# A change to a kernel

A Trainium2 kernel in raw Bass. Each change is traced through the code before it is run; then its result is given, and at the end why.

## The inputs

From the reference program:

~~~python
D_MODEL = 1024
BATCH = 1
SEQ = 256
DEPTH = 2
N_A = DEPTH // 2
N_B = DEPTH - N_A
Q_BLOCK = 128
RMS_EPS = 1e-6
FOX_HEADS = 16
FOX_HEAD_DIM = D_MODEL // FOX_HEADS
FOX_WIDTH = FOX_HEADS * FOX_HEAD_DIM
MLA_HEADS = 16
MLA_NOPE = 64
MLA_ROPE = 32
MLA_V = 64
KV_RANK = 4 * MLA_V
Q_RANK = 12 * MLA_V
ROPE_THETA = 10000.0
D_FF = ((8 * D_MODEL // 3 + 255) // 256) * 256
DEPTH_2 = 1
CHUNK = 64
N_MEM = 256
EPS = 1e-6
SB_HEADS = 8
SB_HEAD_DIM = 64
SB_WIDTH = SB_HEADS * SB_HEAD_DIM
SB_Q_BLOCK = 128
GDN_HEADS = 4
GDN_HEAD_DIM = 128
GDN_WIDTH = GDN_HEADS * GDN_HEAD_DIM
CONV_WIDTH = 4
X_HEADS = 4
X_HEAD_DIM = D_MODEL // X_HEADS
PEER_HEADS = 8
PEER_KEYS = 128
PEER_EXPERTS = PEER_KEYS * PEER_KEYS
PEER_TOPK = 16
PEER_QDIM = 256
PEER_TOKEN_BLOCK = 128
IN_SPLIT_SIZES = (SB_WIDTH, SB_WIDTH, SB_WIDTH, GDN_WIDTH, GDN_WIDTH, GDN_WIDTH, GDN_WIDTH,
                  GDN_HEADS, GDN_HEADS, D_MODEL, D_MODEL)
_drawn_inputs = setup_inputs
def setup_inputs(seed=0):
    out = dict(first_inputs(seed))
    for name, value in second_inputs(seed + 1).items():
        if name != "x":
            out[name + "_2"] = value
    return out
def setup_inputs(seed=0):
    import zlib
    import numpy as np
    out = dict(_drawn_inputs(seed))
    spreads = {}
    factors = {'kv_norm': 4.293,
     'ckv_norm': 3.917,
     'cq_norm': 5.163,
     'gdn_norm_g_2': 4.373,
     'g_cross_2': 6.994,
     'g_mem_2': 6.084,
     'g_final_2': 8.03,
     'g_peer_2': 8.0}
    for name, (base, spread) in spreads.items():
        noise = np.random.default_rng([zlib.crc32(name.encode()), seed]).standard_normal(out[name].shape)
        drawn = base * np.exp(spread * noise) if base else spread * noise
        out[name] = __import__('jax').numpy.asarray(drawn.astype(out[name].dtype))
    for name, factor in factors.items():
        out[name] = (out[name] * factor).astype(out[name].dtype)
    return out
~~~

## The kernel

This version passes the check below. Parts that the changes do not touch are left out, as marked.

~~~python
from contextlib import ExitStack, contextmanager
import numpy as np
import concourse.bass as bass
from concourse import mybir
F32, F32R, U32, I32 = mybir.dt.float32, mybir.dt.float32r, mybir.dt.uint32, mybir.dt.int32
ALU, ACT = mybir.AluOpType, mybir.ActivationFunctionType
AX = mybir.AxisListType.X
ds = bass.ds
P = 128
NT = 2
S = NT * P
D = 1024
KC = D // P
DFF = 2816
FB = DFF // P
EPS = 1e-6
# ... lines 17 to 21 left out
TOPK, PH = 16, 8
# ... lines 23 to 36 left out
NCONST = _at
# ... lines 38 to 72 left out
    def add(self, sem, n=1):
        if self.i is None:
            self.base[sem] = self.base.get(sem, 0) + n
        else:
            self.local[sem] = self.local.get(sem, 0) + n
# ... lines 78 to 81 left out
    def next(self, sem, n=1):
        self.add(sem, n)
        return self.due(sem)
# ... lines 85 to 96 left out
def program(nc, a, out, per_iter):
    with ExitStack() as ctx:
# ... lines 99 to 101 left out
        def sem(name):
            if name not in sems:
                sems[name] = ctx.enter_context(nc.semaphore(name))
            return sems[name]
        ctx.enter_context(nc.allow_non_contiguous_dma(reason="small columns and weight blocks"))
        arena_at = -(-nc.sbuf_base // 32) * 32
        AR = sb("AR", [P, 18200])
        ARH = nc.alloc_sbuf_tensor_at("ARH", [P, 17408], F32R, offset=arena_at)
        ps = ctx.enter_context(nc.psum_tensor("ps", [P, 8, 512], F32))
        CT = sb("CT", [P, NCONST])
        SLOT = [sb(f"SLOT{s}", [P, 4096]) for s in range(4)]
        H = sb("H", [P, NT, D])
        XS = sb("XS", [P, NT, D])
        XT = sb("XT", [P, KC, S])
        XT2 = sb("XT2", [P, KC, S])
        V = sb("V", [P, NT, D])
        OT = sb("OT", [P, KC, S])
        ROWG = sb("ROWG", [P, D])
        GCOL = sb("GCOL", [P, P])
        WF = sb("WF", [P, KC, 16])
        SS = sb("SS", [P, 16])
        RS = sb("RS", [P, 16])
# ... lines 124 to 128 left out
        IDENT = const("ident")
        def arena(off, *shape, parts=P):
            n = int(np.prod(shape))
            v = AR[0:parts, off:off + n]
            assert off + n <= 18200, (off, n)
            if len(shape) == 1:
                return v
            names = "abcde"[:len(shape)]
            return v.rearrange(f"p ({' '.join(names)}) -> p {' '.join(names)}", **{m: k for m, k in zip(names, shape)})
        def halves(off, *shape):
            return view(ARH[:, off:off + int(np.prod(shape))], *shape)
        def view(x, *shape):
            names = "abcde"[:len(shape)]
            return x.rearrange(f"p ({' '.join(names)}) -> p {' '.join(names)}", **{m: k for m, k in zip(names, shape)})
# ... lines 143 to 166 left out
        DG = arena(17920, NT, P)
# ... lines 168 to 182 left out
        VN, OI = view(ROWG[:], NT, 512), V[:, :, 0:512]
        GT = (view(XT2[:].rearrange("p a b -> p (a b)"), NT, D), XS)
        MG = arena(4096, NT, D)
        MEM = arena(8192, NT, D)
        ONX = arena(4096, NT, XD)
        QP = arena(0, 2, S)
        SC, SCR = arena(768, NT, 2, P), arena(1280, NT, 2, P)
        TV, TIF = arena(1792, NT, 2, 16), arena(1920, NT, 2, 16)
        CAND, CANDR = arena(1984, NT, 256), arena(2496, NT, 256)
        BV, PAF, PBF = arena(3008, NT, 16), arena(3104, NT, 16), arena(3136, NT, 16)
        OH = arena(3300, NT, 256)
        GX, AX_, NB = arena(4000, NT, TOPK), arena(4032, NT, TOPK), arena(4064, NT)
        GS, GR = arena(4068, NT), arena(4072, NT)
        DOT, AV = arena(4080, NT, TOPK), arena(4112, NT, TOPK)
# ... lines 197 to 205 stand in the diff
        SMALL = sb("SMALL", [P, 128])
        GSM, AEXP, GDNG = SMALL[:, 0:8], SMALL[:, 8:12], SMALL[:, 12:13]
        GZ, GL, GG = (view(SMALL[:, 16 + 8 * n_:24 + 8 * n_], NT, 4) for n_ in range(3))
        RAW, EX = SMALL[:, 40:72], SMALL[:, 72:104]
        PSCR = sb("PSCR", [P, 16])
        ASCR = sb("ASCR", [P, 64])
        POSI = sb("POSI", [P, S], I32)
        full = {r: [sem(f"full_{r}{b}") for b in range(8)] for r in "va"}
        free = {r: [sem(f"free_{r}{b}") for b in range(8)] for r in "va"}
        here = [sem(f"slot_here{s}") for s in range(4)]
# ... lines 216 to 219 left out
        def inner(x, n):
            shape = list(x.shape)
            names = "abc"[:len(shape) - 1]
            lhs = " ".join(names[:-1]) + f" ({names[-1]} o)"
            return x.rearrange(f"p {lhs} -> p {' '.join(names)} o", o=1).to_broadcast(shape + [n])
# ... lines 225 to 228 left out
        def u_row(j):
            return PAIR[j][:, 0:D]
        def v_row(j):
            return PAIR[j][:, D:2 * D]
        g_at = dict(attn0=0, attn1=8, ffn0=16, ffn1=24, kv=32, ckv=40, cq=42, mix=48, cross=56, mem=64, peer=72, conv=80)
        def gcol(name, k, n):
            o = g_at[name] + k
            return GCOL[:, o:o + n]
# ... lines 237 to 254 left out
        def _(sp):
# ... lines 256 to 261 left out
            def slot(s, *shape):
                return view(SLOT[s][:, 0:int(np.prod(shape))], *shape)
            def row_gain(src):
                sp.wait_ge(sem("rowg_used"), T.due(sem("rowg_used")))
                sp.dma_start(ROWG[:], src.to_broadcast([P, D])).then_inc(sem("rowg_here"), 16)
                T.add(sem("rowg_used"))
# ... lines 268 to 283 left out
            sp.dma_start(IDENT, a["consts"][:, 0:P]).then_inc(sem("ident_here"), 16)
            sp.dma_start(H[:], x_in).then_inc(sem("x_here"), 16)
            for name, src in GAINS:
                r0 = g_at[name]
                sp.dma_start(SLOT[0][r0:r0 + src.shape[0], 0:P], src).then_inc(here[0], 16)
# ... lines 289 to 292 left out
            sp.dma_start(CT[:, P:], a["consts"][:, P:]).then_inc(sem("const_here"), 16)
# ... lines 294 to 349 left out
            for t in range(NT):
                sp.wait_ge(sem("result"), t + 1)
                sp.dma_start(y[:, t, :], H[:, t, :]).then_inc(sem("out_done"), 16)
            sp.wait_ge(sem("out_done"), 16 * NT)
        @block.tensor
        def _(pe):
            T = Tally(pe, "pe", per_iter)
            pending = []
            def first(ins):
                if pending:
                    ins.then_inc(pending.pop(0), 1)
            def take(*banks):
                for b in banks:
                    pe.wait_ge(free["v"][b], T.due(free["v"][b]))
                    pe.wait_ge(free["a"][b], T.due(free["a"][b]))
            evacuated = take
            def release(s):
                pending.append(used[s])
# ... lines 368 to 371 left out
            def group(outp, pairs):
                pairs = list(pairs)
                for n_, (l, r) in enumerate(pairs):
                    m = pe.matmul(outp, l, r, start=(n_ == 0), stop=(n_ == len(pairs) - 1))
                    if n_ < len(pairs) - 1:
                        first(m)
                return m
            def tr(outp, src):
                return pe.transpose(outp, src, IDENT)
            def slot(s, *shape):
                return view(SLOT[s][:, 0:int(np.prod(shape))], *shape)
# ... lines 383 to 392 left out
            def turned(src, n_chunks, banks=(0, 1, 2, 3)):
                pe.wait_ge(sem("xs_ready"), T.next(sem("xs_ready")))
# ... lines 395 to 404 left out
            def norm_t():
                turned(H, KC)
                evacuated(0, 1, 2, 3)
            def cols(X, t, k):
                return X[:, k, t * P:(t + 1) * P]
            def row_tile(s, banks, X, n=512, reader="v"):
                pe.wait_ge(here[s], T.next(here[s], 16))
                w = slot(s, KC, n)
                for t in range(NT):
                    take(banks[t])
                    group(ps[:, banks[t], 0:n], ((cols(X, t, k), w[:, k, :]) for k in range(KC))).then_inc(full[reader][banks[t]], 1)
# ... lines 416 to 421 left out
            def out_begin(ready):
                pe.wait_ge(here[2], T.next(here[2], 16))
# ... lines 424 to 427 left out
            def out_end(ready, bank):
                evacuated(bank)
                for t in range(NT):
                    for k in range(ready, KC):
                        m = pe.matmul(ps[:, 6 + t, :], cols(OT, t, k), slot(2, KC, 512)[:, k, :], start=False, stop=(k == KC - 1))
                    m.then_inc(full["v"][6 + t], 1)
                    T.add(free["v"][6 + t])
                release(2)
                row_tile(3, (2, 3), OT)
# ... lines 437 to 725 left out
            pe.wait_ge(here[3], T.next(here[3], 16))
# ... lines 727 to 733 left out
            for n_, s_ in ((1, 2), (2, 3)):
                pe.wait_ge(here[s_], T.next(here[s_], 16))
# ... lines 736 to 738 left out
            pe.wait_ge(here[0], T.next(here[0], 16))
# ... lines 740 to 746 left out
            def gate_part(n_, b, ks=range(KC)):
                c, t = n_ // 2, n_ % 2
                s_ = 3 - c % 2
                if ks[0] == 0:
                    if t == 0:
                        pe.wait_ge(here[s_], T.next(here[s_], 16))
# ... lines 753 to 831 left out
            def up_part(n_, ks):
                c, t = n_ // 2, n_ % 2
                if n_ == 0 and ks[0] == 0:
                    pe.wait_ge(here[0], T.next(here[0], 16))
# ... lines 836 to 862 left out
            pe.wait_ge(here[1], T.next(here[1], 16))
            for c in range(2):
                for t in range(NT):
                    b = 4 + 2 * c + t
                    take(b)
                    group(ps[:, b, :], ((cols(OT, t, 4 + k), slot(1, 4, D)[:, k, c * 512:(c + 1) * 512]) for k in range(4))).then_inc(full["v"][b], 1)
# ... lines 869 to 879 left out
            def cross_proj():
                for s_, X in ((0, XT), (1, XT2)):
                    pe.wait_ge(here[s_], T.next(here[s_], 16))
# ... lines 883 to 896 left out
            def cross_attend(i, turn_before=True):
# ... lines 898 to 910 left out
                for t in range(NT):
                    m = group(ps[:, 4, t * XD:(t + 1) * XD], ((PT[:, 0, (2 * t + k) * P:(2 * t + k + 1) * P], V[:, k, ds(i * XD, XD)]) for k in range(2)))
                m.then_inc(full["v"][4], 1)
                T.add(free["v"][4])
            def cross_turn():
                evacuated(4)
# ... lines 917 to 923 left out
            evacuated(4, 5, 6, 7)
            flush()
            assert not pending
# ... lines 927 to 929 left out
            assert not pending
            with T.loop("cross", 2) as i:
                cross_scores()
                cross_proj()
                cross_attend(i + 1)
                assert not pending
            cross_scores()
            evacuated(5)
# ... lines 938 to 945 stand in the diff
                take(4 + q)
                group(ps[:, 4 + q, 0:S], ((PW[:, q, k, :], XT[:, k, :]) for k in range(KC))).then_inc(full["a"][4 + q], 1)
                T.add(free["a"][4 + q])
            def match():
                release(0)
                pe.wait_ge(here[1], T.next(here[1], 16))
                evacuated(4, 5)
                take(7)
                for n_ in range(4):
                    t, q = n_ // 2, n_ % 2
                    m = pe.matmul(ps[:, 7, n_ * P:(n_ + 1) * P], QP[:, q, t * P:(t + 1) * P], SUBK[:, q, :], start=True, stop=True)
                    if n_ < 3:
                        first(m)
                m.then_inc(full["v"][7], 1)
                T.add(free["v"][7])
                release(1)
            def mix_v(t, g):
                for j in range(4 * g, 4 * g + 4):
                    pe.wait_ge(sem("diag_ready"), T.next(sem("diag_ready")))
                    for c in range(2):
                        m = pe.matmul(ps[:, 2 * t + c, :], DIAG[:, j, :], v_row(j)[:, c * 512:(c + 1) * 512], start=False, stop=False)
# ... lines 967 to 975 stand in the diff
            assert not pending
            with T.loop("peer", PH - 1) as i:
                query(0)
                mix_v(0, 0)
                query(1)
                mix_v(0, 1)
                match()
# ... lines 983 to 986 left out
                assert not pending
            for t in range(NT):
                for g in range(4):
                    mix_v(t, g)
                for b in (2 * t, 2 * t + 1):
                    pe.matmul(ps[:, b, 0:1], const("zero"), XT[:, 0, 0:1], start=False, stop=True).then_inc(full["v"][b], 1)
                    T.add(free["v"][b])
        @block.scalar
        def _(act):
# ... lines 996 to 998 left out
            def signal(name):
                spare.append(len(spare) % 64)
                act.copy(ASCR[:, spare[-1]:spare[-1] + 1], CT[:, 0:1]).then_inc(sem(name) if isinstance(name, str) else name, 1)
            def root(n=NT):
                act.wait_ge(sem("rms_ready"), T.next(sem("rms_ready")))
                act.activation(RS[:, 0:n], RS[:, 0:n], ACT.Sqrt).then_inc(sem("rstd_ready"), 1)
# ... lines 1005 to 1016 left out
            def turned_probs():
                for hh in range(2):
                    act.wait_ge(full["a"][3 + hh], T.next(full["a"][3 + hh]))
                    act.copy(PT[:, hh, 0:384], ps[:, 3 + hh, 0:384]).then_inc(free["a"][3 + hh], 1)
            def ot_copy(i, b=2):
                act.wait_ge(full["a"][b], T.next(full["a"][b]))
                act.copy(OT[:, ds(i, 1), :].rearrange("p o s -> p (o s)"), ps[:, b, 0:S]).then_inc(free["a"][b], 1)
            def qk_copy(scale):
                act.wait_ge(full["a"][0], T.next(full["a"][0]))
                act.mul(QT[:, 0, :], ps[:, 0, 0:S], scale)
                act.copy(KT[:, 0, :], ps[:, 0, S:2 * S]).then_inc(free["a"][0], 1)
            def high_gu(b):
                act.wait_ge(raw_here[b], T.next(raw_here[b], 32))
                act.copy(WGU[:, b, 0].rearrange("p g k n -> p (g k n)"), SLOT[b][:, 0:2 * KC * P]).then_inc(sem("high_ready"), 1)
            def high_dn(b):
                act.wait_ge(raw_here[2 + b], T.next(raw_here[2 + b], 16))
                act.wait_ge(sem(f"dn_used{b}"), T.due(sem(f"dn_used{b}")))
                act.copy(WDN[:, b, 0, :], SLOT[2 + b][:, 0:D]).then_inc(sem("high_ready"), 1)
# ... lines 1035 to 1038 left out
            def ffn(l):
# ... lines 1040 to 1042 left out
                for g in range(4):
                    act.wait_ge(sem("xt_ready"), T.next(sem("xt_ready")))
                    act.copy(XH[:, 0, 2 * g:2 * g + 2, :], XT[:, 2 * g:2 * g + 2, :]).then_inc(sem("high_ready"), 1)
# ... lines 1046 to 1061 left out
            def fox_copy(h):
# ... lines 1063 to 1069 left out
                act.copy(KT[64:P, 1, :], ps[64:P, 6, 0:S]).then_inc(free["a"][6], 1)
# ... lines 1071 to 1092 left out
            act.copy(KRT[0:96, :], ps[0:96, 4, 0:S]).then_inc(free["a"][4], 1)
            for t in range(NT):
                act.wait_ge(full["a"][t], T.next(full["a"][t]))
                act.copy(KVA[:, t, 0:KVR], ps[:, t, 0:KVR]).then_inc(free["a"][t], 1)
# ... lines 1097 to 1099 left out
            for t in range(NT):
                for c in range(2):
                    b = (2, 3, 6, 7)[2 * t + c]
                    act.wait_ge(full["a"][b], T.next(full["a"][b]))
                    act.copy(KVA[:, t, 384 * c:384 * c + 384], ps[:, b, 0:384]).then_inc(free["a"][b], 1)
            signal("kva_ready")
            root()
            def mla_copy():
                act.wait_ge(full["a"][0], T.next(full["a"][0]))
                act.copy(QRAW[0:96, :, :], view(ps[0:96, 0, :], 2, S)).then_inc(free["a"][0], 1)
                act.wait_ge(full["a"][6], T.next(full["a"][6]))
                act.copy(KT[0:64, :, :], view(ps[0:64, 6, :], 2, S)).then_inc(free["a"][6], 1)
# ... lines 1112 to 1156 left out
            for n_, b in enumerate((0, 7, 2, 3, 4, 5)):
                act.wait_ge(full["a"][b], T.next(full["a"][b]))
                act.copy(PRE[:, 2 * n_:2 * n_ + 2, CONV - 1:], view(ps[:, b, :], 2, S)).then_inc(free["a"][b], 1)
# ... lines 1160 to 1166 left out
            for t in range(NT):
                act.wait_ge(full["a"][6 + t], T.next(full["a"][6 + t]))
                act.activation(V[:, t, 512:], ps[:, 6 + t, :], ACT.Silu).then_inc(free["a"][6 + t], 1)
            act.wait_ge(sem("rnorm_ready"), T.next(sem("rnorm_ready")))
            act.activation(SQ[:], SQ[:], ACT.Sqrt).then_inc(sem("sqrt_ready"), 1)
# ... lines 1172 to 1181 left out
            for t in range(NT):
                act.wait_ge(full["a"][4 + t], T.next(full["a"][4 + t]))
                act.copy(AT[:, t, :], ps[:, 4 + t, :]).then_inc(free["a"][4 + t], 1)
            signal("at_ready")
            gate_out(3, 1)
            for t in range(NT):
                act.wait_ge(full["a"][6 + t], T.next(full["a"][6 + t]))
                act.copy(QKT[:, t, :], ps[:, 6 + t, :]).then_inc(free["a"][6 + t], 1)
            for lev in range(1, 6):
                for t in range(NT):
                    act.wait_ge(full["a"][t], T.next(full["a"][t]))
                    act.copy(PP[:, t, :], ps[:, t, :]).then_inc(free["a"][t], 1)
# ... lines 1194 to 1196 left out
            for t in range(NT):
                act.wait_ge(full["a"][2 + t], T.next(full["a"][2 + t]))
                act.copy(WT[:, t, :], ps[:, 2 + t, :]).then_inc(free["a"][2 + t], 1)
            root(8)
            gate_out(7, 2)
            signal("gt_ready")
            root()
            root()
            def cross_copy():
# ... lines 1206 to 1208 left out
                act.copy(KT[:], view(ps[:, 6, :], 2, S)).then_inc(free["a"][6], 1)
            def cross_turned():
                act.wait_ge(full["a"][3], T.next(full["a"][3]))
                act.copy(PT[:, 0, :], ps[:, 3, :]).then_inc(free["a"][3], 1)
            def cross_out(i):
                act.wait_ge(full["a"][5], T.next(full["a"][5]))
                act.copy(OT[:, ds(i * 2, 2), :], view(ps[:, 5, :], 2, S)).then_inc(free["a"][5], 1)
# ... lines 1216 to 1221 left out
            with T.loop("cross", 2) as i:
                cross_probs()
                cross_copy()
                cross_turned()
                cross_out(i)
            cross_probs()
# ... lines 1228 to 1234 stand in the diff
            def gate_exp(t):
                act.wait_ge(sem("best_ready"), T.next(sem("best_ready")))
                act.activation(GX[:, t, :], BV[:, t, :], ACT.Exp, bias=NB[:, t:t + 1], accum_out=GS[:, t:t + 1]).then_inc(sem("gate_exp"), 1)
            def gelu(t, g):
                act.wait_ge(sem("dots_ready"), T.next(sem("dots_ready")))
                act.activation(AX_[:, t, 4 * g:4 * g + 4], DOT[:, t, 4 * g:4 * g + 4], ACT.Gelu).then_inc(sem("gelu_ready"), 1)
            def diagonals(t, g):
                act.wait_ge(sem("av_ready"), T.next(sem("av_ready")))
                for j in range(4 * g, 4 * g + 4):
                    act.activation(DIAG[:, j, :], IDENT, ACT.Copy, scale=AV[:, t, j:j + 1]).then_inc(sem("diag_ready"), 1)
            def weigh(t, between=None, after=1):
                for g in range(4):
                    gelu(t, g)
# ... lines 1248 to 1256 stand in the diff
                weigh(0, between=lambda: query_copy(1), after=2)
# ... lines 1258 to 1266 stand in the diff
        @block.gpsimd
        def _(pool):
            T = Tally(pool, "pool", per_iter)
            pool.memset(QT[64:P, 0, :], 0.0)
            pool.memset(QT[0:64, 1, :], 0.0)
# ... lines 1272 to 1285 stand in the diff
            chain = sem("dve_chain")
            TT, TS, STT = dve.tensor_tensor, dve.tensor_scalar, dve.scalar_tensor_tensor
            def settled(*banks):
                for b in banks:
                    dve.wait_ge(free["v"][b], T.due(free["v"][b]))
            def rstd(width, n):
                TS(RS[:, 0:n], SS[:, 0:n], 1.0 / width, EPS, ALU.mult, ALU.add).then_inc(chain, 1)
                dve.wait_ge(chain, T.next(chain))
                dve.reciprocal(RS[:, 0:n], RS[:, 0:n]).then_inc(sem("rms_ready"), 1)
                dve.wait_ge(sem("rstd_ready"), T.next(sem("rstd_ready")))
            spare = []
            def signal(name):
                spare.append(34 + len(spare) % 24)
                dve.tensor_copy(SM[:, spare[-1]:spare[-1] + 1], SM[:, 33:34]).then_inc(sem(name), 1)
            def root_mean(src, w, squared=False):
                if squared:
                    m = TT(SS[:, 0:NT], SS[:, 10:10 + NT], SS[:, 10 + NT:10 + 2 * NT], ALU.add)
                else:
                    for t in range(NT):
                        m = STT(XS[:, t, 0:w], src[:, t, 0:w], 1.0, src[:, t, 0:w], ALU.mult, ALU.mult, accum_out=SS[:, t:t + 1])
# ... lines 1306 to 1308 left out
            def scaled(src, w, squared=False):
                root_mean(src, w, squared)
                for t in range(NT):
                    m = TS(DG[:, t, :], IDENT, RS[:, t:t + 1], None, ALU.mult)
                return m
            def gained_rows(dst):
                for t in range(NT):
                    m = STT(dst[:, t, :], H[:, t, :], RS[:, t:t + 1], ROWG[:], ALU.mult, ALU.mult)
                return m
            def gained(X, name, n_chunks, banks=(0, 1, 2, 3), X2=None, name2=None):
                for g in range(n_chunks // 2):
# ... lines 1320 to 1324 left out
                    TT(X[:, 2 * g:2 * g + 2, :], src, inner(gcol(name, 2 * g, 2), S), ALU.mult).then_inc(free["v"][b], 1)
                    T.add(free["v"][b])
            def norm(name, X=None, X2=None, name2=None, src=None, squared=True):
                scaled(H if src is None else src, D, squared).then_inc(sem("xs_ready"), 1)
                gained(XT if X is None else X, name, KC, X2=X2, name2=name2)
            def values(banks_of):
                for c in range(2):
                    for t in range(NT):
                        b = banks_of(c, t)
                        dve.wait_ge(full["v"][b], T.next(full["v"][b]))
                        dve.tensor_copy(V[:, t, c * 512:(c + 1) * 512], ps[:, b, :]).then_inc(free["v"][b], 1)
                        T.add(free["v"][b])
            def residual(banks_of=lambda c, t: 2 * c + t, order=None):
                for c in range(2):
                    for t in range(NT):
                        b = banks_of(c, t)
                        dve.wait_ge(full["v"][b], T.next(full["v"][b]))
                        half = H[:, t, c * 512:(c + 1) * 512]
                        TT(half, half, ps[:, b, :], ALU.add).then_inc(free["v"][b], 1)
                        T.add(free["v"][b])
                        settled(b)
                        m = STT(XS[:, t, c * 512:(c + 1) * 512], half, 1.0, half, ALU.mult, ALU.mult, accum_out=SS[:, 10 + NT * c + t:11 + NT * c + t])
                m.then_inc(chain, 1)
                dve.wait_ge(chain, T.next(chain))
# ... lines 1349 to 1354 left out
            def attend_tail(i):
                for hh in range(2):
                    dve.wait_ge(sem("probs_ready"), T.next(sem("probs_ready")))
                dve.reciprocal(SM[:, 16:24], SM[:, 8:16]).then_inc(chain, 1)
# ... lines 1359 to 1372 left out
            def low_dn(b):
                dve.wait_ge(sem("high_ready"), T.next(sem("high_ready")))
                low(WDN[:, b, 1, :], SLOT[2 + b][:, 0:D], WDN[:, b, 0, :]).then_inc(used[2 + b], 1)
# ... lines 1376 to 1388 left out
            def ffn(l):
                scaled(H, D, squared=True).then_inc(sem("xs_ready"), 1)
                for g in range(4):
                    dve.wait_ge(full["v"][g], T.next(full["v"][g]))
                    TT(XT[:, 2 * g:2 * g + 2, :], view(ps[:, g, :], 2, S), inner(gcol(f"ffn{l}", 2 * g, 2), S), ALU.mult).then_inc(free["v"][g], 1)
# ... lines 1394 to 1419 left out
            scaled(H, D).then_inc(sem("xs_ready"), 1)
# ... lines 1421 to 1432 left out
            STT(LF[:], LF[:], 0.0, LF2[:], ALU.min, ALU.subtract).then_inc(chain, 1)
# ... lines 1434 to 1439 left out
            TS(CUMT[:], ps[0:16, 5, 0:S], -1.0, None, ALU.mult).then_inc(free["v"][5], 1)
# ... lines 1441 to 1444 left out
            def fox_scores(i):
                for hh in range(2):
                    dve.wait_ge(full["v"][1 + hh], T.next(full["v"][1 + hh]))
                    STT(LG[:, hh, 0:P], ps[:, 1 + hh, 0:P], CQ[:, 0, ds(i * 2 + hh, 1)], CAUSAL[:, P:2 * P], ALU.add, ALU.add)
                    STT(LG[:, hh, P:3 * P], ps[:, 1 + hh, P:3 * P], CQ[:, 1, ds(i * 2 + hh, 1)], CAUSAL, ALU.add, ALU.add).then_inc(free["v"][1 + hh], 1)
# ... lines 1450 to 1469 left out
            TS(ang, posf, const("inv_freq", 96), None, ALU.mult).then_inc(chain, 1)
            dve.wait_ge(chain, T.next(chain))
            MAGIC = 12582912.0
            for n_, quarter in ((0, 0.25), (1, 0.0)):
                x, k = ANG[R96, n_, :], posf
                TS(k, ang, 1.0 / TWO_PI, quarter, ALU.mult, ALU.add).then_inc(chain, 1)
                dve.wait_ge(chain, T.next(chain))
                TS(k, k, MAGIC, None, ALU.add).then_inc(chain, 1)
                dve.wait_ge(chain, T.next(chain))
                TS(k, k, MAGIC, None, ALU.subtract).then_inc(chain, 1)
                dve.wait_ge(chain, T.next(chain))
                STT(x, k, -PI_PARTS[0], ang, ALU.mult, ALU.add).then_inc(chain, 1)
                dve.wait_ge(chain, T.next(chain))
                STT(x, k, -PI_PARTS[1], x, ALU.mult, ALU.add).then_inc(chain, 1)
                dve.wait_ge(chain, T.next(chain))
                STT(x, k, -PI_PARTS[2], x, ALU.mult, ALU.add).then_inc(chain, 1)
                dve.wait_ge(chain, T.next(chain))
                TS(x, x, quarter * TWO_PI, 3.1415925, ALU.add, ALU.min).then_inc(chain, 1)
                dve.wait_ge(chain, T.next(chain))
                TS(x, x, -3.1415925, None, ALU.max).then_inc(chain, 1)
# ... lines 1490 to 1496 left out
            scaled(KVA, KVR).then_inc(sem("xs_ready"), 1)
# ... lines 1498 to 1513 left out
            scaled(KVA, QR).then_inc(sem("xs_ready"), 1)
# ... lines 1515 to 1608 left out
            STT(GG, GZ, -1.0, outer(AEXP, NT), ALU.mult, ALU.mult).then_inc(chain, 1)
            dve.wait_ge(chain, T.next(chain))
            signal("g_ready")
            for n_ in range(4):
                dve.wait_ge(full["v"][4 + n_], T.next(full["v"][4 + n_]))
                TS(SQ[:, 2 * n_:2 * n_ + 2, :], view(ps[:, 4 + n_, :], 2, S), EPS, None, ALU.add).then_inc(free["v"][4 + n_], 1)
                T.add(free["v"][4 + n_])
            settled(4, 5, 6, 7)
            dve.reciprocal(SQ[:], SQ[:]).then_inc(sem("rnorm_ready"), 1)
# ... lines 1618 to 1639 left out
            for t in range(NT):
                dve.wait_ge(full["v"][t], T.next(full["v"][t]))
                TT(view(KBG[:, t, :], GH, P), view(ps[:, t, :], GH, P), inner(BE[:, t, :], P), ALU.mult)
                TT(view(KD[:, t, :], GH, P), view(ps[:, t, :], GH, P), inner(EX[:, 8 + 4 * t:12 + 4 * t], P), ALU.mult).then_inc(free["v"][t], 1)
                T.add(free["v"][t])
            for t in range(NT):
                dve.wait_ge(full["v"][2 + t], T.next(full["v"][2 + t]))
                TT(view(VB[:, t, :], GH, P), view(ps[:, 2 + t, :], GH, P), inner(BT[:, t, :], P), ALU.mult).then_inc(free["v"][2 + t], 1)
                T.add(free["v"][2 + t])
            settled(2, 3)
            for t in range(NT):
                dve.wait_ge(full["v"][4 + t], T.next(full["v"][4 + t]))
                TT(view(AA[:, t, :], GH, P), view(ps[:, 4 + t, :], GH, P), inner(BT[:, t, :], P), ALU.mult).then_inc(chain, 1)
# ... lines 1653 to 1663 left out
            for t in range(NT):
# ... lines 1665 to 1668 left out
                TT(view(UI[:, t, :], GH, P), outer(IDENT, GH), view(UI[:, t, :], GH, P), ALU.subtract).then_inc(chain, 1)
# ... lines 1670 to 1688 left out
            for c in range(4):
# ... lines 1690 to 1696 left out
                TT(view(ST, GH, P), view(ST, GH, P), inner(EX[:, 16 + 4 * c:20 + 4 * c], P), ALU.mult).then_inc(chain, 1)
# ... lines 1698 to 1709 left out
                half = slice(c // 2 * 512, c // 2 * 512 + 512)
                TT(MG[:, c % 2, half], ps[:, c, :], GT[0][:, c % 2, half], ALU.mult).then_inc(free["v"][c], 1)
# ... lines 1712 to 1715 left out
            dve.tensor_reduce(SS[:, 0:8], VN[:].rearrange("p t (h d) -> p (t h) d", h=GH), AX, ALU.add).then_inc(chain, 1)
# ... lines 1717 to 1722 left out
            TT(OI[:], OI[:], V[:, :, 512:], ALU.mult).then_inc(chain, 1)
            dve.wait_ge(chain, T.next(chain))
            signal("og_ready")
            for g in range(2):
                dve.wait_ge(full["v"][g], T.next(full["v"][g]))
                TS(OT[:, 4 + 2 * g:6 + 2 * g, :], view(ps[:, g, :], 2, S), GDNG, None, ALU.mult).then_inc(free["v"][g], 1)
                T.add(free["v"][g])
            dve.wait_ge(sem("gt_ready"), T.next(sem("gt_ready")))
            for c in range(2):
                for t in range(NT):
                    b = 4 + 2 * c + t
                    half = XS[:, t, c * 512:(c + 1) * 512]
                    dve.wait_ge(full["v"][b], T.next(full["v"][b]))
                    TT(half, ps[:, b, :], half, ALU.mult).then_inc(free["v"][b], 1)
                    T.add(free["v"][b])
            settled(*range(8))
            TT(MG[:], MG[:], XS[:], ALU.add).then_inc(chain, 1)
# ... lines 1740 to 1746 left out
            scaled(MEM, D).then_inc(sem("xs_ready"), 1)
            residual()
            gained(XT2, "mem", KC, (4, 5, 6, 7))
            settled(4, 5, 6, 7)
            scaled(H, D, squared=True).then_inc(sem("xs_ready"), 1)
            values(lambda c, t: 4 + 2 * c + t)
            gained(XT, "cross", KC)
            def cross_scores():
# ... lines 1755 to 1757 left out
                settled(1)
                dve.tensor_reduce(SM[:, 0:2], view(LG[:, 0, :], 2, S), AX, ALU.max, negate=True).then_inc(sem("max_ready"), 1)
            def cross_tail():
                dve.wait_ge(sem("probs_ready"), T.next(sem("probs_ready")))
                dve.reciprocal(SM[:, 16:18], SM[:, 8:10]).then_inc(chain, 1)
                dve.wait_ge(chain, T.next(chain))
                dve.wait_ge(full["v"][4], T.next(full["v"][4]))
                for t in range(NT):
                    m = TS(ONX[:, t, :], ps[:, 4, t * XD:(t + 1) * XD], SM[:, 16 + t:17 + t], None, ALU.mult)
                m.then_inc(free["v"][4], 1)
                T.add(free["v"][4])
            with T.loop("cross", 3) as i:
                cross_scores()
# ... lines 1771 to 1789 stand in the diff
                    dve.tensor_copy(SM[:, spare[-1]:spare[-1] + 1], SM[:, 33:34])
                def top16(sets, values_, replaced, vals, idx):
                    bear()
                    for s_ in sets:
                        m = dve.max(vals(s_)[:, 0:8], values_(s_))
                    m.then_inc(chain, 1)
                    dve.wait_ge(chain, T.next(chain))
                    bear()
                    for s_ in sets:
                        dve.max_index(idx(s_)[:, 0:8], vals(s_)[:, 0:8], values_(s_))
                        m = dve.match_replace(replaced(s_), vals(s_)[:, 0:8], values_(s_), -3.0e38)
# ... lines 1801 to 1803 left out
                    for s_ in sets:
                        m = dve.max(vals(s_)[:, 8:16], replaced(s_))
# ... lines 1806 to 1808 left out
                    for s_ in sets:
                        m = dve.max_index(idx(s_)[:, 8:16], vals(s_)[:, 8:16], replaced(s_))
                    m.then_inc(chain, 1)
                    dve.wait_ge(chain, T.next(chain))
                top16(range(2), lambda q: SC[:, t, q, :], lambda q: SCR[:, t, q, :], lambda q: TV[:, t, q, :], lambda q: TIX[:, t, q, :])
                dve.tensor_copy(TIF[:, t], TIX[:, t])
                TT(view(CAND[:, t, :], 16, 16), inner(TV[:, t, 0, :], 16), outer(TV[:, t, 1, :], 16), ALU.add).then_inc(chain, 1)
# ... lines 1816 to 1819 left out
                TS(NB[:, t:t + 1], BV[:, t, 0:1], -1.0, None, ALU.mult).then_inc(sem("best_ready"), 1)
# ... lines 1821 to 1837 left out
                STT(PAF[:, t, :], PAF[:, t, :], float(P), PBF[:, t, :], ALU.mult, ALU.add).then_inc(chain, 1)
# ... lines 1839 to 1845 left out
            def gates(t):
                dve.wait_ge(sem("gate_exp"), T.next(sem("gate_exp")))
                dve.reciprocal(GR[:, t:t + 1], GS[:, t:t + 1]).then_inc(chain, 1)
                dve.wait_ge(chain, T.next(chain))
                TS(GX[:, t, :], GX[:, t, :], GR[:, t:t + 1], None, ALU.mult).then_inc(chain, 1)
# ... lines 1851 to 1863 left out
            def finish(t):
                for b in (2 * t, 2 * t + 1):
                    dve.wait_ge(full["v"][b], T.next(full["v"][b]))
                for c in range(2):
                    b = 2 * t + c
                    half, square = H[:, t, c * 512:(c + 1) * 512], XT[:, 4 * t + 2 * c:4 * t + 2 * c + 2, :]
                    TT(half, half, ps[:, b, :], ALU.add).then_inc(free["v"][b], 1)
                    T.add(free["v"][b])
                    settled(b)
                    m = STT(square.rearrange("p a b -> p (a b)"), half, 1.0, half, ALU.mult, ALU.mult, accum_out=SS[:, c:c + 1])
                m.then_inc(chain, 1)
                dve.wait_ge(chain, T.next(chain))
                TT(SS[:, 2:3], SS[:, 0:1], SS[:, 1:2], ALU.add).then_inc(chain, 1)
                dve.wait_ge(chain, T.next(chain))
                TS(RS[:, t:t + 1], SS[:, 2:3], 1.0 / D, EPS, ALU.mult, ALU.add).then_inc(chain, 1)
                dve.wait_ge(chain, T.next(chain))
                dve.reciprocal(RS[:, t:t + 1], RS[:, t:t + 1]).then_inc(sem("rms_ready"), 1)
                dve.wait_ge(sem("rstd_ready"), T.next(sem("rstd_ready")))
# ... lines 1882 to 1889 stand in the diff
                    route(t)
            unit(0)
            unit(1, between=lambda: finish(0))
            finish(1)
PER_ITER = {
    "sp:fox": dict(slot_used0=1, slot_used1=1),
# ... lines 1896 to 1900 left out
    "sp:route": dict(slot_used0=1, slot_used1=1),
# ... lines 1902 to 1911 left out
    "pe:peer": dict(slot_here0=16, free_a4=1, diag_ready=32, free_a5=1, slot_here1=16, free_v7=1),
# ... lines 1913 to 1954 left out
~~~

## The check

Each version is built for the chip and then run in the instruction-level simulator with its race detector on. The run must end, and the outputs must be finite and agree with the reference within bounds. A version can fail by a data race, a semaphore race, a deadlock, NaN or inf, wrong values, a read of memory that it has not written, or a refusal by the build. The simulator fills memory that was never written with NaN and refuses most reads of bytes that still belong to an earlier tile.

## Change 1, to the kernel above

~~~diff
--- before.py
+++ after.py
@@ -197,9 +197,11 @@
         DIAG = arena(5600, RING, P)
         SUBK = arena(7650, 2, P)
         PW = view(XT2[:].rearrange("p a b -> p (a b)"), 2, KC, P)
-        PAIR = [SLOT[j // 2][:, (j % 2) * 2 * D:(j % 2 + 1) * 2 * D] for j in range(8)]
+        PAIR = [SLOT[j // 2][:, (j % 2) * 2 * D:(j % 2 + 1) * 2 * D] for j in range(4)]
         PAIR += [AR[:, 7960 + 2 * D * j:7960 + 2 * D * (j + 1)] for j in range(5)]
-        PAIR += [OT[:].rearrange("p a b -> p (a b)"), XS[:].rearrange("p a b -> p (a b)"), CT[:, 256:256 + 2 * D]]
+        PAIR += [XS[:].rearrange("p a b -> p (a b)"), CT[:, 256:256 + 2 * D]]
+        LATE = len(PAIR)
+        PAIR += [SLOT[2 + j // 2][:, (j % 2) * 2 * D:(j % 2 + 1) * 2 * D] for j in range(4)] + [OT[:].rearrange("p a b -> p (a b)")]
         TIX, BP, PA, PB = (sb(n_, s_, U32) for n_, s_ in (("TIX", [P, NT, 2, 16]), ("BP", [P, NT, 16]), ("PA", [P, NT, 16]), ("PB", [P, NT, 16])))
         IX = sb("IX", [P, NT, TOPK], U32)
         BA, BT, BE = sb("BA", [P, NT, 8]), sb("BT", [P, NT, 4]), sb("BE", [P, NT, 4])
@@ -938,8 +940,61 @@
             out_begin(4)
             cross_attend(3)
             cross_turn()
-            out_end(4, 5)
-            norm_t()
+            evacuated(5)
+            def co(s_, b, t, ks):
+                w = slot(s_, KC, 512)
+                for k in ks:
+                    m = pe.matmul(ps[:, b, :], cols(OT, t, k), w[:, k, :], start=(k == 0), stop=(k == KC - 1))
+                    if k < KC - 1:
+                        first(m)
+                m.then_inc(full["v"][b], 1)
+                T.add(free["v"][b])
+            def tile_turned(t, banks):
+                pe.wait_ge(sem("xs_ready"), T.next(sem("xs_ready")))
+                for g, b in enumerate(banks):
+                    take(b)
+                    for n_ in range(4):
+                        k = 4 * g + n_
+                        m = pe.matmul(ps[:, b, n_ * P:(n_ + 1) * P], H[:, t, k * P:(k + 1) * P], DG[:, t, :], start=True, stop=True)
+                        if n_ < 3:
+                            first(m)
+                    m.then_inc(full["v"][b], 1)
+                    T.add(free["v"][b])
+            def tile_query(t, banks, b_):
+                own = slice(t * P, (t + 1) * P)
+                if t == 0:
+                    pe.wait_ge(here[0], T.next(here[0], 16))
+                    pe.wait_ge(here[1], T.next(here[1], 16))
+                evacuated(*banks)
+                for q in range(2):
+                    take(4 + q)
+                    group(ps[:, 4 + q, 0:P], ((PW[:, q, k, :], XT[:, k, own]) for k in range(KC))).then_inc(full["a"][4 + q], 1)
+                    T.add(free["a"][4 + q])
+                if t == 1:
+                    release(0)
+                evacuated(4, 5)
+                take(b_)
+                for q in range(2):
+                    m = pe.matmul(ps[:, b_, q * P:(q + 1) * P], QP[:, q, own], SUBK[:, q, :], start=True, stop=True)
+                    if q == 0:
+                        first(m)
+                m.then_inc(full["v"][b_], 1)
+                T.add(free["v"][b_])
+                if t == 1:
+                    release(1)
+            co(2, 6, 0, range(4, KC))
+            pe.wait_ge(here[3], T.next(here[3], 16))
+            take(2)
+            co(3, 2, 0, range(KC))
+            co(2, 7, 1, range(4, KC))
+            release(2)
+            tile_turned(0, (0, 1))
+            tile_query(0, (0, 1), 0)
+            take(3)
+            co(3, 3, 1, range(KC))
+            pending.append(sem("co_used"))
+            tile_turned(1, (1, 2))
+            tile_query(1, (1, 2), 7)
             def query(q):
                 if q == 0:
                     pe.wait_ge(here[0], T.next(here[0], 16))
@@ -967,9 +1022,6 @@
                         if c == 0:
                             first(m)
                     m.then_inc(ring_used[j], 1)
-            query(0)
-            query(1)
-            match()
             take(0, 1, 2, 3)
             for b in range(4):
                 first(pe.matmul(ps[:, b, :], const("zero"), XT[:, 0:2, :], start=True, stop=False))
@@ -1228,7 +1280,9 @@
             cross_turned()
             cross_out(2)
             cross_out(3)
-            root()
+            def root_of(t):
+                act.wait_ge(sem("rms_ready"), T.next(sem("rms_ready")))
+                act.activation(RS[:, t:t + 1], RS[:, t:t + 1], ACT.Sqrt).then_inc(sem("rstd_ready"), 1)
             def query_copy(q):
                 act.wait_ge(full["a"][4 + q], T.next(full["a"][4 + q]))
                 act.copy(QP[:, q, :], ps[:, 4 + q, 0:S]).then_inc(free["a"][4 + q], 1)
@@ -1248,9 +1302,11 @@
                     diagonals(t, g)
                     if g == after and between:
                         between()
-            query_copy(0)
-            query_copy(1)
-            for t in range(NT):
+            for t in range(NT):
+                root_of(t)
+                for q in range(2):
+                    act.wait_ge(full["a"][4 + q], T.next(full["a"][4 + q]))
+                    act.copy(QP[:, q, t * P:(t + 1) * P], ps[:, 4 + q, 0:P]).then_inc(free["a"][4 + q], 1)
                 gate_exp(t)
             with T.loop("peer", PH - 1) as i:
                 query_copy(0)
@@ -1258,9 +1314,6 @@
                 gate_exp(0)
                 weigh(1)
                 gate_exp(1)
-            def root_of(t):
-                act.wait_ge(sem("rms_ready"), T.next(sem("rms_ready")))
-                act.activation(RS[:, t:t + 1], RS[:, t:t + 1], ACT.Sqrt).then_inc(sem("rstd_ready"), 1)
             weigh(0)
             weigh(1, between=lambda: root_of(0))
             root_of(1)
@@ -1272,14 +1325,16 @@
             pool.memset(KT[64:P, 0, :], 0.0)
             pool.memset(KT[0:64, 1, :], 0.0).then_inc(sem("pads_ready"), 1)
             pairs = a["peer_uv"]
-            def gather(t):
+            def gather(t, first=False):
                 pool.wait_ge(sem("expert_ready"), T.next(sem("expert_ready")))
                 for j in range(RING):
+                    if j == LATE and first:
+                        pool.wait_ge(sem("co_used"), 1)
                     pool.wait_ge(ring_used[j], T.next(ring_used[j]))
                     pool.indirect_dma_start(PAIR[j], None, pairs, bass.IndirectOffsetOnAxis(IX[:, t, j:j + 1], 0)).then_inc(gathered[j], 16)
-            for _ in range(PH):
+            for n_ in range(PH):
                 for t in range(NT):
-                    gather(t)
+                    gather(t, first=(n_ == 0 and t == 0))
         @block.vector
         def _(dve):
             T = Tally(dve, "dve", per_iter)
@@ -1771,19 +1826,49 @@
                 cross_tail()
             cross_scores()
             cross_tail()
-            residual(lambda c, t: (6, 2)[c] + t)
-            norm("peer")
+            def grown(t, c, b):
+                dve.wait_ge(full["v"][b], T.next(full["v"][b]))
+                half = H[:, t, c * 512:(c + 1) * 512]
+                TT(half, half, ps[:, b, :], ALU.add).then_inc(free["v"][b], 1)
+                T.add(free["v"][b])
+                settled(b)
+                return STT(V[:, t, c * 512:(c + 1) * 512], half, 1.0, half, ALU.mult, ALU.mult, accum_out=SS[:, 10 + NT * c + t:11 + NT * c + t])
+            def tile_norm(t, banks):
+                own = slice(t, t + 1)
+                TT(SS[:, own], SS[:, 10 + t:11 + t], SS[:, 12 + t:13 + t], ALU.add).then_inc(chain, 1)
+                dve.wait_ge(chain, T.next(chain))
+                TS(RS[:, own], SS[:, own], 1.0 / D, EPS, ALU.mult, ALU.add).then_inc(chain, 1)
+                dve.wait_ge(chain, T.next(chain))
+                dve.reciprocal(RS[:, own], RS[:, own]).then_inc(sem("rms_ready"), 1)
+                dve.wait_ge(sem("rstd_ready"), T.next(sem("rstd_ready")))
+                TS(DG[:, t, :], IDENT, RS[:, own], None, ALU.mult).then_inc(sem("xs_ready"), 1)
+                for g, b in enumerate(banks):
+                    dve.wait_ge(full["v"][b], T.next(full["v"][b]))
+                    TT(XT[:, 4 * g:4 * g + 4, t * P:(t + 1) * P], view(ps[:, b, :], 4, P), inner(gcol("peer", 4 * g, 4), P), ALU.mult).then_inc(free["v"][b], 1)
+                    T.add(free["v"][b])
+            def tile_rows(t):
+                STT(V[:, t, :], H[:, t, :], RS[:, t:t + 1], ROWG[:], ALU.mult, ALU.mult).then_inc(chain, 1)
+                dve.wait_ge(chain, T.next(chain))
+            def tile_scores(t, b):
+                dve.wait_ge(full["v"][b], T.next(full["v"][b]))
+                dve.tensor_copy(SC[:, t], view(ps[:, b, 0:2 * P], 2, P)).then_inc(free["v"][b], 1)
+                T.add(free["v"][b])
+                settled(b)
+            grown(0, 0, 6)
+            grown(0, 1, 2).then_inc(chain, 1)
+            dve.wait_ge(chain, T.next(chain))
+            tile_norm(0, (0, 1))
+            grown(1, 0, 7)
             dve.wait_ge(sem("rowg_here"), T.next(sem("rowg_here"), 16))
-            gained_rows(V).then_inc(chain, 1)
-            dve.wait_ge(chain, T.next(chain))
-            signal("rowg_used")
+            tile_rows(0)
+            tile_scores(0, 0)
             def scores():
                 dve.wait_ge(full["v"][7], T.next(full["v"][7]))
                 dve.tensor_copy(SC[:], view(ps[:, 7, :], NT, 2, P)).then_inc(free["v"][7], 1)
                 T.add(free["v"][7])
                 settled(7)
-            def route(t):
-                if t == 0:
+            def route(t, ready=False):
+                if t == 0 and not ready:
                     scores()
                 def bear():
                     spare.append(34 + len(spare) % 24)
@@ -1882,8 +1967,14 @@
                 if t == 0:
                     dve.wait_ge(sem("rowg_here"), T.next(sem("rowg_here"), 16))
                 STT(H[:, t, :], H[:, t, :], RS[:, t:t + 1], ROWG[:], ALU.mult, ALU.mult).then_inc(sem("result"), 1)
-            for t in range(NT):
-                route(t)
+            route(0, ready=True)
+            grown(1, 1, 3).then_inc(chain, 1)
+            dve.wait_ge(chain, T.next(chain))
+            tile_norm(1, (1, 2))
+            tile_rows(1)
+            signal("rowg_used")
+            tile_scores(1, 7)
+            route(1, ready=True)
             with T.loop("peer", PH - 1) as i:
                 for t in range(NT):
                     unit(t)
~~~

### Trace

1. The diff, hunk by hunk.
   - PAIR order changes. 0-3 are SLOT0/1, 4-8 are the arena from column 7960, 9 is XS, 10 is CT, LATE = 11, 11-14 are SLOT2/3, and 15 is OT.
   - PE: `out_end(4, 5)` and `norm_t()` become per-tile `co`, `tile_turned` and `tile_query`, on banks 6, 2, 7, 0, 1, 4, 5, 3. The first `query(0)`, `query(1)`, `match()` are removed.
   - ACT: one `root()` becomes `root_of(t)` per tile, with `QP` copied by 128-column halves.
   - Pool: the first gather waits on `co_used` before j = 11.
   - DVE: `residual`, `norm` and `gained_rows` become `grown`, `tile_norm`, `tile_rows` and `tile_scores`. `route(0)` moves ahead of the second half of tile 1.

2. PSUM on PE. `out_begin(4)` has begun banks 6 and 7, and its body is partly left out. `co(2, 6, 0, range(4, KC))` has start=(k == 0), which is false for k = 4..7, so it continues the sum as `out_end` did. `co(3, 2, 0, range(KC))` starts bank 2 with k = 0. Bank 2 is preceded by `take(2)` and bank 3 by `take(3)`. In `tile_turned`, four start=True matmuls share a bank, each a single-matmul group on its own 128 columns. The Trainium skill's PSUM page says a first matmul clears bits and leaves data, so the earlier columns survive.

3. Is there a deadlock between PE and DVE? PE order is: full 6, full 2, full 7, then wait xs_ready. DVE order is: grown 6, grown 2, tile_norm(0), which needs rms/rstd from ACT `root_of(0)` and then signals xs_ready. PE fills banks 0 and 1, and DVE frees them. PE `evacuated(0, 1)` passes, banks 4 and 5 go to ACT, and ACT copies QP. PE then fills bank 0 with scores. DVE meanwhile does grown(1,0,7), tile_rows(0) and tile_scores(0,0). PE goes on to bank 3 while DVE runs route(0). ACT waits best_ready for `gate_exp(0)`, which route(0) gives before DVE needs `root_of(1)`. DVE then takes bank 3 and does tile_norm(1), which signals xs_ready again. PE fills banks 1 and 2, both freed. Bank 7 was freed by grown(1,0,7). No cycle appears.

4. Slot waits. here[3] gets one explicit wait in place of row_tile's. here[0] and here[1] are each waited once, at t == 0. `release(2)` is kept, and `release(0)` and `release(1)` are at t == 1. Slot 3 gets `co_used` instead. Slots 0 and 1 hold PW/SUBK staging only nominally, since the reads are from PW in XT2 and from SUBK at 7650..7905. The SP side is left out.

5. Does the first gather overwrite something still in use? It begins when route(0) has signalled `expert_ready` (the signalling line is left out, but the wait is `pool.wait_ge(sem("expert_ready"), ...)`). At that point DVE still has `grown(1, 1, 3)`, `tile_norm(1, (1, 2))` and `tile_rows(1)` ahead, and PE has at least `tile_turned(1, ...)` and `tile_query(1, ...)`. What those read and write is H, V, RS, SS, XT, XT2 (PW), SUBK, QP, ROWG, DG, GCOL, IDENT, and for `co(3, 3, 1, ...)` also OT and SLOT3.
   - SLOT3 and OT are j = 13, 14 and 15, at or above LATE = 11. `pending.append(sem("co_used"))` follows co(3,3), and `first(m)` in tile_turned(1) attaches it to a matmul there. MATMULs complete in program order, so that increment covers co. The value 1 is reached once. This closes.
   - SLOT2, j = 11 and 12, is read by co(2,7), which is earlier still. Closed by the same wait.
   - XS is j = 9. The new STT square output goes to V rather than XS, so XS has no user here. Closed.
   - CT columns 256..2303 are j = 10. IDENT is columns 0:P, outside. GCOL is its own buffer.
   - SUBK ends at 7906 and the arena pairs begin at 7960. Closed.

6. DG remains from that list. It is `DG = arena(17920, NT, P)`: AR columns 17920..18175, tile 0 in 17920..18047 and tile 1 in 18048..18175. The arena pairs are `AR[:, 7960 + 2 * D * j:7960 + 2 * D * (j + 1)]`, 2048 columns each. They start at 7960, 10008, 12056, 14104 and 16152, and the last ends at 18200. The last one covers all of DG. In the new list it is PAIR[8].

7. Is the write to PAIR[8] held back? In `gather(0, first=True)`, j = 8 is below LATE = 11, so the `co_used` wait has not been issued. What precedes it is `expert_ready` and `ring_used[8]`. The printed increments of ring_used are in `mix_v`, which runs after this whole stretch. The first value's source is left out; but if it came after tile 1's turn, the added `co_used` gate would have nothing to guard. So the indirect DMA into columns 16152..18199 can begin right after route(0).

8. Who touches DG[:, 1, :] after that? DVE: `TS(DG[:, t, :], IDENT, RS[:, own], None, ALU.mult).then_inc(sem("xs_ready"), 1)` with t = 1, issued after route(0) and after the rstd round trip. PE: `pe.matmul(..., H[:, t, k * P:(k + 1) * P], DG[:, t, :], ...)`, eight times. Neither waits on `gathered[8]`, and the DMA waits on neither. This is write against write and write against read on columns 18048..18175. In the old order both tiles' norm and transpose ended before route(0), so the same overlap (then PAIR[12]) was harmless.

9. Could the tile 0 part be hit too? DG[:, 0, :] is read in tile_turned(0), whose results route(0) depends on, so that part is ordered. Only tile 1 is exposed. If the gather lands between the DVE write and the PE reads, table values replace the diagonal. If DVE writes late, expert row columns are spoiled. Either is also a wrong value, but the detector reports the unordered pair first.

10. Remaining places. `tile_rows(1)` writes V[:, 1], and grown(1,1)'s squares are earlier on DVE with a chain wait between. `gate_exp(0)` uses GX, BV, NB and GS at 3008 and 4000..4069, away from QP at 0..511. The QP write for t = 1 is on other columns than t = 0. `signal("rowg_used")` comes after both rows. Nothing else found.

11. Forecast: the gather for tile 0 into PAIR[8] is unordered with DVE's write and PE's reads of DG[:, 1, :]. The overlap follows from printed addresses. The only reservation is the unseen first increment of ring_used. A data race is expected.

Verdict before the run: it fails with a data race (chance of passing: 5 in 100).

### Result

The version failed with a data race.

~~~text
RaceCondition: Single-core race (core 0)
WRITE(AR) without proper synchronization with prior op WRITE(AR) that updates gathered8 to 16, but this WRITE only waited on gathered8 >= 0. The prior op is SDMA packets on SWDGE queue 0 (qPoolDynamic) engines 0,1,2,3,4,5,6,7,8,9,10,11,12,13,14,15 (#8 on engine 0).
Prior Instruction I-4990 :  PL DMACopy out=[dt.float32@AR_set+16152:[[18200, 128], [1, 2048]]] in=[dt.float32@in_peer_uv_set:[[2048, 16384], [1, 2048]], dt.uint32@IX_set+8:[[32, 128], [1, 1]], R[Pool_last_index_4988]] queue=qPoolDynamic mode=Copy oob_is_err=True cce_op=AluOpType.bypass single_packet=False ant_dge_precooked=False  update:S[gathered8]+=16
Current Instruction I-7263 : DVE TensorScalarPtr wait:S[rstd_ready]>=13 out=[dt.float32@AR_set+18048:[[18200, 128], [1, 128]]] in=[dt.float32@CT_set:[[3953, 128], [1, 128]], dt.float32@RS_set+1:[[16, 128], [1, 1]]] op0=AluOpType.mult reverse0=False op1=AluOpType.bypass reverse1=False apply_transpose=False is_tensor_scalar_addr=False is_scalar_tensor_tensor=False is_tensor_tensor_scan=False negate_second_output=False  update:S[xs_ready]++1
~~~

## Trying a fix

Steps 6 to 8 found this: I-4990 fills PAIR[8] from AR+16152 and updates gathered8, while DVE's I-7263 writes DG[:, 1, :] at AR+18048. PAIR[8] must join the LATE pairs, and co_used must follow tile 1's transposes, because its present matmul precedes seven DG reads.

~~~diff
--- before.py
+++ after.py
@@ -199,7 +199,8 @@
         PW = view(XT2[:].rearrange("p a b -> p (a b)"), 2, KC, P)
         PAIR = [SLOT[j // 2][:, (j % 2) * 2 * D:(j % 2 + 1) * 2 * D] for j in range(4)]
-        PAIR += [AR[:, 7960 + 2 * D * j:7960 + 2 * D * (j + 1)] for j in range(5)]
+        PAIR += [AR[:, 7960 + 2 * D * j:7960 + 2 * D * (j + 1)] for j in range(4)]
         PAIR += [XS[:].rearrange("p a b -> p (a b)"), CT[:, 256:256 + 2 * D]]
         LATE = len(PAIR)
+        PAIR += [AR[:, 7960 + 2 * D * 4:7960 + 2 * D * 5]]
         PAIR += [SLOT[2 + j // 2][:, (j % 2) * 2 * D:(j % 2 + 1) * 2 * D] for j in range(4)] + [OT[:].rearrange("p a b -> p (a b)")]
         TIX, BP, PA, PB = (sb(n_, s_, U32) for n_, s_ in (("TIX", [P, NT, 2, 16]), ("BP", [P, NT, 16]), ("PA", [P, NT, 16]), ("PB", [P, NT, 16])))
@@ -993,6 +994,6 @@
             take(3)
             co(3, 3, 1, range(KC))
+            tile_turned(1, (1, 2))
             pending.append(sem("co_used"))
-            tile_turned(1, (1, 2))
             tile_query(1, (1, 2), 7)
             def query(q):
~~~

LATE becomes 10 and the list still holds 16 pairs. The increment now rides on the first projection matmul of tile_query(1), after all eight reads of DG[:, 1, :], and those follow DVE's write through xs_ready. PE reaches it without any gather, so no cycle appears, and the pending list still empties. The count stays 1. The remaining risk is a second race that the first hid, likely in left-out route or constant reads. Chance of passing: 86 in 100.

The patched version passed the check.

The pass confirms that the reported race is gone and that the order has no deadlock in the simulator; the patched version was not run on a chip. The patch cures the fault: the pair over `DG` is filled only after tile 1's transposes. It gives up some overlap, since the `SLOT2`, `SLOT3` and `OT` pairs now wait for those transposes too. `LATE = 8` with the moved increment would gate `XS` and `CT` as well. Neither hunk was tested alone.

## Why change 1 failed

The deciding rule is in the DMA page of the Trainium skill: a DMA's data is known to have landed only once its full completion count has been waited for. The diagonal's write had no such wait, and the gather had none on the diagonal's last reader. Before the change both diagonals had been written and read before `route(0)`.

A chip would be exposed too: a late DMA could replace the diagonal before TensorE reads it, or the diagonal could spoil 128 columns of a gathered expert row.

The trace in hindsight. Steps 6 to 8 decided it, and they hold. The former index 12 of the pair in step 8 agrees with a recount.

Step 7 inferred from the purpose of `co_used` that `ring_used[8]` starts open, since the first increment is left out; the reported DMA for tile 0 ahead of the diagonal write settles that. The `expert_ready` signal and the SP side in steps 4 and 5 also rested on left-out lines. The TensorE reads of step 8 likely raced as well, but the message names only the two writes. The deadlock and PSUM doubts of steps 2 and 3 are closed for the simulator by the patched version, which keeps the order on PE and DVE.

To carry over. When a norm is split by tile so that a gather starts between the tiles, compare the address range of every scratch buffer the later tile still uses with each gather destination. Check that the added gate stands before the first overlapping one, and that its increment comes after the last use of the buffer.
